# A change to a kernel

A Trainium2 kernel in Tile. Each change is traced through the code before it is run; then its result is given, and at the end why.

## The inputs

From the reference program:

~~~python
D_MODEL = 1024
BATCH = 1
SEQ = 256
DEPTH = 1
HEAD_DIM = 64
N_GROUPS = 4
GROUP_WIDTH = D_MODEL // N_GROUPS
H_FOX = GROUP_WIDTH // HEAD_DIM
H_DIFF = GROUP_WIDTH // HEAD_DIM
DIFF_QK_DIM = HEAD_DIM // 2
H_DSA = GROUP_WIDTH // HEAD_DIM
H_IDX = 4
D_IDX = 64
K_SEL_MAX = 256
CONV_CH = GROUP_WIDTH
CONV_WIDTH = 31
Q_BLOCK = 128
NUM_BUCKETS = 32
MAX_DISTANCE = 128
N_BIAS_HEADS = H_DIFF + H_DSA
N_EXPERTS = 32
TOP_K = 4
D_FF = D_MODEL
SWIGLU_LIMIT = 7.0
SWIGLU_ALPHA = 1.702
FORGET_BIAS_INIT = 4.0
DEEPNORM_ALPHA = (2 * DEPTH) ** 0.25
DEEPNORM_BETA = (8 * DEPTH) ** -0.25
LN_EPS = 1e-5
IN_WIDTHS = (GROUP_WIDTH, GROUP_WIDTH, GROUP_WIDTH, H_FOX,
             GROUP_WIDTH, GROUP_WIDTH, GROUP_WIDTH,
             GROUP_WIDTH, GROUP_WIDTH, GROUP_WIDTH, H_IDX * D_IDX, D_IDX, H_IDX,
             2 * CONV_CH)
N_IN = sum(IN_WIDTHS)
SPLIT_POINTS = tuple(sum(IN_WIDTHS[:i + 1]) for i in range(len(IN_WIDTHS) - 1))
V_SLOTS = (2, 6, 9)
F_SLOT = 3
~~~

The reference program's inputs, by name, type and shape:

~~~text
x: float32 [1, 256, 1024]
rel_bias: float32 [32, 8]
w_in: float32 [1, 1024, 3144]
forget_b: float32 [1, 4]
diff_lambda: float32 [1, 4, 32]
diff_norm_g: float32 [1, 64]
conv_w: float32 [1, 31, 256]
conv_b: float32 [1, 256]
conv_ln_g: float32 [1, 256]
conv_ln_b: float32 [1, 256]
w_out: float32 [1, 1024, 1024]
ln1_g: float32 [1, 1024]
ln1_b: float32 [1, 1024]
router_w: float32 [1, 1024, 32]
router_b: float32 [1, 32]
w_gu: float32 [1, 32, 1024, 2048]
b_gu: float32 [1, 32, 2048]
w_down: float32 [1, 32, 1024, 1024]
b_down: float32 [1, 32, 1024]
ln2_g: float32 [1, 1024]
ln2_b: float32 [1, 1024]
~~~

## The kernel

This version passes the check below. Parts that the changes do not touch are left out, as marked.

~~~python
import math
from contextlib import ExitStack
import numpy as np
import concourse.bass as bass
import concourse.tile as tile
from concourse import mybir
from concourse.bass import ds
import concourse._compat as _compat
def _warn_once_fixed(msg, *args, **kwargs):
    pass
_compat.warn_once_per_call_stack = _warn_once_fixed
_compat.log.warn_once_per_call_stack = _warn_once_fixed
try:
    bass.log.warn_once_per_call_stack = _warn_once_fixed
except Exception:
    pass
F32 = mybir.dt.float32
F32R = mybir.dt.float32r
I32 = mybir.dt.int32
AF = mybir.ActivationFunctionType
OP = mybir.AluOpType
AX = mybir.AxisListType
PSUM = bass.MemoryType.PSUM
PE, DVE, ACT, SP = (mybir.EngineType.PE, mybir.EngineType.DVE, mybir.EngineType.Activation,
                    mybir.EngineType.SP)
L, D, E, SLOTS = 256, 1024, 32, 32
ALPHA = 2 ** 0.25
EPS = 1e-5
LAMBDA_INIT = 0.8 - 0.6 * math.exp(0.0)
NEG = -1e30
BIG = 3e38
RING = 16
SLOT = 2048
KEEP = 6
CT = 16
WARM = 8
WARM3 = 8
WARM4 = 2
_W = (256, 256, 256, 4, 256, 256, 256, 256, 256, 256, 256, 64, 4, 512)
_N = ("fq", "fk", "fv", "ff", "dq", "dk", "dv", "sq", "sk", "sv", "iq", "ik", "iw", "cu")
_OFF = {n: (sum(_W[:i]), w) for i, (n, w) in enumerate(zip(_N, _W))}
CHUNKS = (("iq",), ("ik", "iw", "ff"), ("cu", 0), ("cu", 1), ("dq",), ("dk",), ("dv",), ("sq",), ("sk",), ("sv",),
          ("fq",), ("fk",), ("fv",))
def _cols(c):
    if len(c) == 2:
        o = _OFF[c[0]][0] + 256 * c[1]
        return [(o, 256)]
    return [_OFF[n] for n in c]
CW = [sum(w for _, w in _cols(c)) for c in CHUNKS]
NWI = len(CHUNKS)
_STAY = [("ident", 128), ("ones", 128), ("strict", 128), ("iota", 128), ("krow", 32), ("kcol", 2), ("sigma", 32),
         ("rep", 128), ("qmask", 4), ("half", 1), ("g1", 8), ("b1", 8)]
_FIRST = [("tri", 128), ("tri1", 128), ("causal", 256), ("hmask", 2), ("fb", 4), ("rb", 32), ("lam", 128), ("dng", 1),
          ("cw", 62), ("cb", 2), ("clg", 2), ("clb", 2), ("rw", 256)]
PK, PKW = {}, []
# ... lines 56 to 61 left out
_ORDER = [(0,), (13, 17, 21, 25), (1,), (5, 12), (14, 18, 22, 26), (2,), (6, 11), (15, 19, 23, 27), (3,), (7, 10),
          (16, 20, 24, 28), (4,), (8, 9), (29, 30, 31)]
SIGMA = [r for b in _ORDER for r in b]
BATCHES, HOME, BATCH = [], [], []
# ... lines 66 to 69 left out
NPASS = [-(-min(L, 4 * L // max(1, _r)) // 32) for _r in SIGMA]
NR = RING + 1
TAIL = 3
def _buckets():
    n = np.arange(L)
    nf = np.maximum(n, 1).astype(np.float32)
    large = 16 + (np.log(nf / np.float32(16)) / np.float32(math.log(128 / 16)) * np.float32(16)).astype(np.int32)
    return np.where(n < 16, n, np.minimum(large, 31))
def layout(x, rel_bias, w_in, forget_b, diff_lambda, diff_norm_g, conv_w, conv_b, conv_ln_g, conv_ln_b,
           w_out, ln1_g, ln1_b, router_w, router_b, w_gu, b_gu, w_down, b_down, ln2_g, ln2_b):
    f = np.float32
    A = {}
# ... lines 82 to 97 left out
    P = {}
# ... lines 99 to 117 left out
    P["dng"] = np.tile(diff_norm_g[0], 2)[:, None]
# ... lines 119 to 131 left out
def body(ctx, tc, nc, A, out):
    pk_p = ctx.enter_context(tc.tile_pool(name="pk", bufs=1))
    ring = ctx.enter_context(tc.tile_pool(name="ring", bufs=1))
    ps = ctx.enter_context(tc.tile_pool(name="ps", bufs=1, space=PSUM))
# ... lines 136 to 138 left out
    V, S, T, G = nc.vector, nc.scalar, nc.tensor, nc.gpsimd
    def bank(tag, shape, name=None):
        return ps.tile(shape, F32, name=name or tag, tag=tag)
# ... lines 142 to 144 left out
    def slot(name="s", stay=False):
        i = free_slots.pop(0)
        t = fixed.get(i)
        if t is None:
            t = ring.tile([128, SLOT], F32, name=f"{name}{len(where)}", tag=f"w{i}")
            if stay:
                fixed[i] = t
        where[id(t)] = i, t
        return t
    def prefetch(keep, most=32):
        while len(free_slots) > keep and len(tiles) < min(len(srcs), most):
            src, w = srcs[len(tiles)]
            t = slot("w", len(tiles) >= NWI + 4)
            nc.sync.dma_start(t[:, :w], src)
            tiles.append(t)
    def free(*ts, keep=KEEP):
        free_slots.extend(where[id(t)][0] for t in ts)
        prefetch(keep)
    pk = [pk_p.tile([128, PKW[0]], F32, name="pk0")]
    def par(n, m=None):
        i, o, w = PK[n]
        return pk[i][:, o:o + (m or w)]
    ident = par("ident")
    bgs = [pk_p.tile([128, 512], F32, name=f"bg{i}") for i in range(2)]
    bd = pk_p.tile([128, 256], F32, name="bd")
    R1 = pk_p.tile([128, 2, 32], F32, name="R1")
    gates = pk_p.tile([128, 2, 32], F32, name="gates")
    fe = ExitStack()
    fp = fe.enter_context(tc.tile_pool(name="fe", bufs=1))
    fw = fe.enter_context(tc.tile_pool(name="few", bufs=2))
    xt = fp.tile([128, 8, L], F32, name="xt", tag="xt")
    xhl = [slot(), slot()]
    xh, xl = [t.rearrange("p (k n) -> p k n", k=8) for t in xhl]
    t5 = fp.tile([128, 8, L], F32, name="t5", tag="t5")
# ... lines 179 to 183 left out
    pk.append(fp.tile([128, PKW[1]], F32, name="pk1"))
# ... lines 185 to 190 left out
    def warm(tag, n, t=ident):
        p = bank(tag, [128, 128], "warm")
        for _ in range(n):
            T.matmul(p, t, t, start=True, stop=True)
    zero = fp.tile([128, 128], F32, name="zero", tag="sg")
    V.memset(zero, 0.0)
    warm("b7", WARM, zero)
    def rsqrt(t):
        G.tensor_tensor(t, t, par("half").to_broadcast(list(t.shape)), op=OP.pow)
    def R(t):
        return t.bitcast(F32R)
    def split(hi, lo, src):
        S.activation(R(hi), src, AF.Copy)
        V.tensor_tensor(R(lo), src, hi, op=OP.subtract)
    def mm3(o, l, r, first, last):
        for i, (x, y) in enumerate(((0, 0), (0, 1), (1, 0))):
            T.matmul(o, R(l[x]), R(r[y]), start=first and i == 0, stop=last and i == 2)
# ... lines 208 to 210 left out
    def view(t, c):
        return t[:, :8 * CW[c] if c < NWI else SLOT].rearrange("p (k n) -> p k n", k=8 if c < NWI else 2)
    def prep_hi(c):
        hi[c] = [slot("h")]
        S.activation(R(view(hi[c][0], c)), view(tiles[c], c), AF.Copy)
    def prep_lo(c, eng=V):
        hi[c].append(slot("l"))
        W[c] = [view(t, c) for t in hi[c]]
        eng.tensor_tensor(R(W[c][1]), view(tiles[c], c), W[c][0], op=OP.subtract)
        free(tiles[c], keep=KEEP)
    def prep(c, eng=V):
        prep_hi(c)
        prep_lo(c, eng)
    def prep_halves(c):
        hi[c] = [slot("h"), slot("l")]
        src, *W[c] = [view(t, c) for t in (tiles[c], *hi[c])]
        for k in (0, 4):
            split(*[w[:, k:k + 4] for w in (*W[c], src)])
        free(tiles[c], keep=KEEP)
    def done(c, keep=KEEP):
        free(*hi.get(c, [tiles[c]]), keep=keep)
    def projT(c, tag, rows=(128, 128)):
        p = bank(tag, [128, len(rows), L], "pj")
        for b, n in enumerate(rows):
            for k in range(8):
                o = slice(b * 128, b * 128 + n)
                if c in W:
                    mm3(p[:n, b], [w[:, k, o] for w in W[c]], (xh[:, k], xl[:, k]), k == 0, k == 7)
                else:
                    T.matmul(p[:n, b], view(tiles[c], c)[:, k, o], xt[:, k], start=k == 0, stop=k == 7)
        return p
    def projR(c, p, tbs=(0, 1)):
        for tb in tbs:
            s = slice(tb * 128, tb * 128 + 128)
            for k in range(8):
                mm3(p[:, tb], (xh[:, k, s], xl[:, k, s]), [w[:, k] for w in W[c]], k == 0, k == 7)
    def evac(name, p, scale=1.0, tag=None):
        t = fp.tile([128, 2, 256], F32, name=name, tag=tag or name)
        S.activation(t, p, AF.Copy, scale=scale)
        return t
    mx = fp.tile([128, 4, 2, 4], F32, name="mx")
    sm = fp.tile([128, 4, 2, 4], F32, name="sm")
    def soft(gi, qb, srcs_, biases):
        kl = 128 * (qb + 1)
        Pt = fw.tile([128, 4, L], F32, name="Pt", tag="Pt", bufs=3)
        m = mx[:, gi, qb]
        s = sm[:, gi, qb]
        for i in range(4):
            V.tensor_tensor_reduce(Pt[:, i, :kl], srcs_[i], biases[i], 1.0, -BIG, OP.add, OP.max, m[:, i:i + 1])
        V.tensor_scalar(m, m, -1.0, None, op0=OP.mult)
        for i in range(4):
            S.activation(Pt[:, i, :kl], Pt[:, i, :kl], AF.Exp, bias=m[:, i:i + 1], accum_out=s[:, i:i + 1])
        return Pt, s
    def soft64(gi, qb, pp, biasf):
        return soft(gi, qb, [pp(h) for h in range(4)], [biasf(h) for h in range(4)])
    def norm64(Ps, qb):
        kl = 128 * (qb + 1)
        Pt, s = Ps
        V.reciprocal(s, s)
        for h in range(4):
            V.tensor_scalar(Pt[:, h, :kl], Pt[:, h, :kl], s[:, h:h + 1], None, op0=OP.mult)
        return Pt
    def scores64(q, k, qb, tags, extra=None):
        kl = 128 * (qb + 1)
        p = [bank(t, [128, 2, kl], "sc") for t in tags]
        for h in range(4):
            r = slice(64 * (h % 2), 64 * (h % 2) + 64)
            T.matmul(p[h % 2][:, h // 2], q[r, h // 2, qb * 128:qb * 128 + 128], k[r, h // 2, :kl], start=True,
                     stop=extra is None)
            if extra is not None:
                extra(p[h % 2][:, h // 2], h, qb)
        return lambda h: p[h % 2][:, h // 2]
# ... lines 283 to 295 left out
    def pt_tile():
        t = slot()
        return t, t[:, :1536].rearrange("p (h b n) -> p h b n", h=4, b=3)
    def pv(PT, v, tag):
        py = bank(tag, [128, 2, L], "py")
        for h in range(4):
            r = slice(64 * (h % 2), 64 * (h % 2) + 64)
            T.matmul(py[r, h // 2], v[:, 0, 64 * h:64 * h + 64], PT[:, h, 0:2], start=True, stop=False)
            T.matmul(py[r, h // 2, 128:], v[:, 1, 64 * h:64 * h + 64], PT[:, h, 2], start=False, stop=True)
        return py
# ... lines 306 to 313 left out
    iq = fp.tile([128, 2, L], F32, name="iq", tag="q1")
# ... lines 315 to 318 left out
    ik = fp.tile([128, L], F32, name="ik")
    iwT = fp.tile([8, L], F32, name="iwT")
# ... lines 321 to 327 left out
    for tb in range(2):
# ... lines 329 to 336 left out
    rwg = fp.tile([128, 2, 8, 32], F32, name="rwg")
# ... lines 338 to 341 left out
    iw16 = fp.tile([128, 2, 4], F32, name="iw16")
    lf = fp.tile([128, 2, 4], F32, name="lf")
    V.tensor_scalar(iw16, p[:, :, 0:4], 1.0 / 16, None, op0=OP.mult)
    V.tensor_tensor(lf, p[:, :, 4:8], par("fb")[:, None, :].to_broadcast([128, 2, 4]), op=OP.add)
    rsum = fp.tile([128, 2, 32], F32, name="rsum")
    V.tensor_reduce(rsum, rwg.rearrange("p i k e -> p i e k"), AX.X, OP.add)
    rel = pk_p.tile([128, 2, 2, L], F32, name="rel", tag="z")
    rel0 = fp.tile([128, 2, 2, 128], F32, name="rel0", tag="q2")
# ... lines 350 to 354 left out
    for qb, r in ((1, rel), (0, rel0)):
        kl = 128 * (qb + 1)
        sc = fp.tile([128, L], F32, name=f"isc{qb}")[:, :kl]
# ... lines 358 to 362 left out
    def topk(qb, r0, r1):
        sc = isc[qb]
        for r in range(r0, r1):
            m8 = fw.tile([128, 8], F32, name="m8", tag="m8")
            V.max(m8, sc)
            V.match_replace(sc, m8, sc, -BIG)
        if r1 == 8:
            V.tensor_scalar(sc, sc, -2e38, NEG, op0=OP.is_gt, op1=OP.mult)
    prep_hi(5)
    lt = fp.tile([128, 2, 32], F32, name="lt")
    lam4 = par("lam").rearrange("p (a b c) -> p a b c", a=2, b=2)
    V.tensor_tensor(lt, lam4[:, :, 0], lam4[:, :, 1], op=OP.mult)
    ls = fp.tile([128, 2], F32, name="ls")
    V.tensor_reduce(ls, lt, AX.X, OP.add)
    nlf = fp.tile([128, 2, 4], F32, name="nlf")
# ... lines 378 to 381 left out
    S.activation(lf, lf, AF.Ln, bias=1.0)
# ... lines 383 to 385 left out
    cga = fp.tile([128, 2, 30 + L], F32, name="cga", tag="cga")
    G.memset(cga[:, :, :30], 0.0)
    sg = fp.tile([128, 2, L], F32, name="sg", tag="sg")
    S.activation(sg, pg, AF.Sigmoid)
    V.tensor_tensor(cga[:, :, 30:], pa, sg, op=OP.mult)
    cv = [fp.tile([128, 2, L], F32, name=f"cv{i}") for i in range(2)]
    cw = par("cw").rearrange("p (b j) -> p b j", b=2)
    prod = fp.tile([128, 2, L], F32, name="prod", tag="sg")
    def conv_pool(j0, j1):
        for j in range(j0, j1):
            o = prod if j else cv[0]
            G.tensor_tensor(o, cga[:, :, j:j + L], cw[:, :, j:j + 1].to_broadcast([128, 2, L]), op=OP.mult)
            if j:
                G.tensor_tensor(cv[0], cv[0], prod, op=OP.add)
    def conv_vec(j0, j1):
        for j in range(j0, j1):
            for b in range(2):
                x, w = cga[:, b, j:j + L], cw[:, b, j:j + 1]
                if j == CT:
                    V.tensor_scalar(cv[1][:, b], x, w, par("cb")[:, b:b + 1], op0=OP.mult, op1=OP.add)
                else:
                    V.scalar_tensor_tensor(cv[1][:, b], x, w, cv[1][:, b], op0=OP.mult, op1=OP.add)
# ... lines 408 to 410 left out
    nlam = fp.tile([128, 1], F32, name="nlam")
    V.tensor_tensor(nlam, ls[:, 1:2], ls[:, 0:1], op=OP.subtract)
    V.tensor_scalar(nlam, nlam, -LAMBDA_INIT, None, op0=OP.add)
    dng = fp.tile([128, 1], F32, name="dng")
# ... lines 415 to 424 left out
    def scores_diff(qb):
        kl = 128 * (qb + 1)
        p = [bank(f"b{2 + a}", [128, 2, kl], "ds") for a in range(4)]
        for hp in range(2):
            for a in range(4):
                r = slice(32 * a, 32 * a + 32)
                T.matmul(p[a][:, hp], dq[r, hp, qb * 128:qb * 128 + 128], dk[r, hp, :kl], start=True, stop=True)
        return p
    def soft_diff(ds_, qb, hp):
        kl = 128 * (qb + 1)
        return soft(1 + 2 * hp, qb, [ds_[a][:, hp] for a in range(4)],
                    [t5[:, 2 * hp + a // 2, L - kl:] for a in range(4)])
    Pdt = slot()
    Pd = [Pdt[:, 512 * qb:512 + 1024 * qb].rearrange("p (h n) -> p h n", h=4) for qb in range(2)]
    def norm_diff(Ps, qb, hp):
        kl = 128 * (qb + 1)
        Pt, s = Ps
        V.reciprocal(s, s)
        s2 = s.rearrange("p (h m) -> p h m", m=2)[:, :, 1]
        V.tensor_scalar(s2, s2, nlam, None, op0=OP.mult)
        for j in range(2):
            d = Pd[qb][:, 2 * hp + j]
            V.tensor_scalar(d, Pt[:, 2 * j, :kl], s[:, 2 * j:2 * j + 1], None, op0=OP.mult)
            V.scalar_tensor_tensor(d, Pt[:, 2 * j + 1, :kl], s[:, 2 * j + 1:2 * j + 2], d, op0=OP.mult, op1=OP.add)
# ... lines 449 to 459 left out
    dbias = [fp.tile([128, 4, 128], F32, name="dbias0"), t5[:, 4:8]]
# ... lines 461 to 506 left out
    py = pv(PT, dv, "b5")
    free(Pdt, PTt)
    y2 = fp.tile([128, 2, L], F32, name="y2", tag="sg")
# ... lines 510 to 516 left out
    rms = fp.tile([128, 8], F32, name="rms")
# ... lines 518 to 526 left out
    rs = fp.tile([128, 2, 32], F32, name="rsx")
# ... lines 528 to 531 left out
    def decay(o, h, qb):
        T.matmul(o, nlf[:, 0, h:h + 1].to_broadcast([128, 128]), triw[:, :128 * (qb + 1)], start=False, stop=qb == 0)
        if qb:
            T.matmul(o[:, 128:], nlf[:, 1, h:h + 1].to_broadcast([128, 128]), tri, start=False, stop=True)
    f1 = scores64(fq, fk, 1, ("b2", "b3"), decay)
    rx = fp.tile([128, 8, 64], F32, name="rx", tag="q1")
# ... lines 538 to 552 left out
    V.scalar_tensor_tensor(y2, py, dng, y2, op0=OP.mult, op1=OP.mult)
# ... lines 554 to 558 left out
    xs = fp.tile([128, 2, D], F32, name="xs", tag="xt")
    nc.scalar.dma_start(xs, A["xs"])
    mix = [[bank(f"b{t}", [128, 512], "mix") for t in ts] for ts in ((0, 5), (1, 3))]
    def out_proj(c, k0, tbs=(0, 1)):
        w = W[NWI + c]
        for tb in tbs:
            for k in range(2):
                y = [t[:, k0 + k, tb * 128:tb * 128 + 128] for t in (yh, yl)]
                for n in range(2):
                    mm3(mix[tb][n], y, [t[:, k, n * 512:n * 512 + 512] for t in w], c == 0 and k == 0, c == 3 and k == 1)
        if 1 in tbs:
            done(NWI + c, 4)
# ... lines 571 to 577 left out
    cz = fp.tile([128, 2, 2, 128], F32, name="cz", tag="q2")
    pc = bank("b6", [128, 2, 2, 128], "pc")
    for tb in range(2):
        for b in range(2):
            T.transpose(pc[:, tb, b], cv[0][:, b, tb * 128:tb * 128 + 128], ident)
    st = fp.tile([128, 2, 6], F32, name="st", tag="st")
    mv = fp.tile([128, 2, 2], F32, name="mv", tag="mv")
    for tb in range(2):
        V.bn_stats(st[:, tb], pc[:, tb].rearrange("p a b -> p (a b)"))
    for tb in range(2):
# ... lines 588 to 590 left out
    for tb in range(2):
# ... lines 592 to 597 left out
    for tb in range(2):
        for b in range(2):
            T.transpose(pz[:, b, tb], cz[:, tb, b], ident)
    cl = fp.tile([128, 2, L], F32, name="cl", tag="k2")
    cs = fp.tile([128, 2, L], F32, name="cs", tag="cga")
# ... lines 603 to 607 left out
    V.tensor_tensor(cl, cl, cs, op=OP.mult)
    split(yh[:, 6:8], yl[:, 6:8], cl)
    prep_lo(16)
    bg = fp.tile([128, 512], F32, name="bg", tag="cga")
    nc.sync.dma_start(bg, A["bg"])
    out_proj(1, 4, (1,))
    py = pv(PT, fv, "b4")
# ... lines 615 to 621 left out
    def layernorm_stats(v):
        st = pk_p.tile([128, 2, 6], F32, name="lst", tag="lst")
        mv = pk_p.tile([128, 3], F32, name="lmv", tag="lmv", bufs=2)
        for n in range(2):
            V.bn_stats(st[:, n], v[:, n * 512:n * 512 + 512])
        V.bn_aggr(mv[:, 0:2], st)
        V.tensor_scalar(mv[:, 1:2], mv[:, 1:2], EPS, None, op0=OP.add)
        rsqrt(mv[:, 1:2])
        return mv
    z = pk_p.tile([128, 2, D], F32, name="z", tag="z")
    zT = fp.tile([128, 8, L], F32, name="zT", tag="t5")
    pl = [bank(t, [128, 32], "pl") for t in ("b4", "b6")]
    lg = pk_p.tile([128, 2, 36], F32, name="lg")
    lr = fp.tile([128, 2, 36], F32, name="lr")
    lb = fp.tile([128, 2, 32], F32, name="lb")
    m8 = pk_p.tile([128, 2, 8], F32, name="rm8")
    m4 = fp.tile([128, 2, 8], F32, name="rm4")
    sel = pk_p.tile([128, 2, 32], F32, name="sel")
    gs = pk_p.tile([128, 2], F32, name="gs")
    nm = pk_p.tile([128, 4], F32, name="nm")
# ... lines 642 to 644 left out
    def residual(tb):
        for n in range(2):
            o = z[:, tb, n * 512:n * 512 + 512]
            V.scalar_tensor_tensor(o, xs[:, tb, n * 512:n * 512 + 512], ALPHA, mix[tb][n], op0=OP.mult, op1=OP.add)
    def z_trans(tb):
        for g in range(2):
            p = bank(("b2", "b7")[g], [128, 4, 128], "zt")
            for a in range(4):
                k = 4 * g + a
                T.transpose(p[:, a], z[:, tb, k * 128:k * 128 + 128], ident)
            S.activation(zT[:, 4 * g:4 * g + 4, tb * 128:tb * 128 + 128], p, AF.Copy)
    def logits(tb):
        for k in range(8):
            T.matmul(pl[tb], zT[:, k, tb * 128:tb * 128 + 128], rwg[:, 0, k], start=k == 0, stop=k == 7)
    def normalize(tb):
        mv = mvs[tb]
        V.scalar_tensor_tensor(nm[:, tb:tb + 1], mv[:, 0:1], -1.0, mv[:, 1:2], op0=OP.mult, op1=OP.mult)
        V.scalar_tensor_tensor(lb[:, tb], rs[:, 0], nm[:, tb:tb + 1], rs[:, 1], op0=OP.mult, op1=OP.add)
        S.activation(z[:, tb], z[:, tb], AF.Identity, bias=nm[:, tb:tb + 1], scale=mv[:, 1:2])
    def choose(tb):
        V.scalar_tensor_tensor(lg[:, tb, :32], pl[tb], mvs[tb][:, 1:2], lb[:, tb], op0=OP.mult, op1=OP.add)
        V.max(m8[:, tb], lg[:, tb, :32])
        V.tensor_copy(m4[:, tb, :4], m8[:, tb, :4])
        V.match_replace(lr[:, tb], m4[:, tb], lg[:, tb], -BIG)
        V.tensor_scalar(sel[:, tb], lr[:, tb, :32], -2e38, None, op0=OP.is_lt)
# ... lines 670 to 675 left out
    for tb in range(2):
        logits(tb)
    for tb in range(2):
        normalize(tb)
    warm("b0", WARM3)
    for tb in range(2):
        choose(tb)
    V.tensor_scalar(nm[:, 2:4], m8[:, :, 0], -1.0, None, op0=OP.mult)
    for tb in range(2):
        S.activation(gates[:, tb], lg[:, tb, :32], AF.Exp, bias=nm[:, 2 + tb:3 + tb])
    fe.close()
    mo = ctx.enter_context(tc.tile_pool(name="mo", bufs=1))
    iota = par("iota")
    def one(name, *shape, dt=F32):
        return mo.tile([128, *shape], dt, name=name)
# ... lines 691 to 696 left out
    gp = one("gp", 2, E + 1)
    cnt = mo.tile([1, E], I32, name="cnt")
    eid = mo.tile([1, E], I32, name="eid")
    kr = mo.tile([32, E], F32, name="kr")
    kc = mo.tile([32, 3], F32, name="kc")
    perm = mo.tile([32, E], F32, name="perm")
    XGs = [one(f"XG{i}", 8, 4 * SLOTS) for i in range(2)]
    P = one("P", 2, 4, SLOTS)
    PG = one("PG", 2, 2, 4, SLOTS)
# ... lines 706 to 708 left out
    Px = one("Px", 2, 4, SLOTS)
    PGx = one("PGx", 2, 2, 4, SLOTS)
# ... lines 711 to 720 left out
    def gather_mm(X, P, p, k0, nk):
        for a in range(nk):
            k = k0 + a
            for tb in range(2):
                i = X.matmul(p[:, a], z[:, tb, k * 128:k * 128 + 128], P[:, tb], start=tb == 0, stop=tb == 1)
        return i
    def gather_ev(X, p, XG, k0, nk):
        for a in range(nk):
            k = k0 + a
            i = X.tensor_scalar(XG[:, k], p[:, a], par("g1")[:, k:k + 1], par("b1")[:, k:k + 1], op0=OP.mult, op1=OP.add)
        return i
    def order():
        pr_ = bank("b0", [32, E], "kr")
        pc_ = bank("b5", [32, 1], "kc")
        for tb in range(2):
            T.matmul(pr_, par("ones")[:, 0:32], sel[:, tb], start=tb == 0, stop=tb == 1)
        for tb in range(2):
# ... lines 738 to 751 left out
        for tb in range(2):
# ... lines 753 to 759 left out
        def transposed(src, tT, tag):
            p = po[tag] = bank(tag, [128, L], "oT")
            for tb in range(2):
                T.transpose(p[0:32, tb * 128:tb * 128 + 128], src[:, tb], ident)
            S.activation(tT, p[0:32], AF.Copy)
        def permuted(tT, tag):
            p = po[tag][:, 0:2 * E].rearrange("p (t e) -> p t e", t=2)
            for tb in range(2):
                T.matmul(p[:, tb], tT[:, tb * 128:tb * 128 + 128], perm, start=True, stop=True)
            return p
# ... lines 770 to 787 left out
        V.tensor_copy(gp[:, :, :E], pG)
    G.tensor_tensor(R(sels[0]).rearrange("p (q s) -> p q s", q=4), par("qmask")[:, :, None].to_broadcast([128, 4, SLOTS]),
                    par("rep")[:, 0:1, None].to_broadcast([128, 4, SLOTS]), op=OP.mult)
    order()
    pb_ = [bank(f"b{i}", [128, 512], "moe") for i in range(8)]
    e0 = tiles[NWI + 4:]
    assert len(e0) == 12 and len(free_slots) >= 3
    queue = [(where[id(t)][1], None) for t in e0]
    while free_slots:
        queue.append((slot("w", True), None))
    queue += [(fixed[RING], None), (rest, "rest")]
    assert len(queue) == NR and len({id(t) for t, _ in queue}) == NR
    slots, n_used = {}, {id(t): 0 for t, _ in queue}
    for e in range(E):
        for c in range(12):
            t, before = queue.pop(0)
            n_used[id(t)] += e > 0
            slots[e, c] = t, before, n_used[id(t)]
            queue.append((t, (e, c)))
        if e == E - TAIL - 1:
            g2b2, g2b2_before = queue.pop(0)
            n_used[id(g2b2)] += 1
            g2b2_n = n_used[id(g2b2)]
    def sem(name, n=None):
        if n is None:
            return tc.alloc_semaphore(name)
        return [tc.alloc_semaphore(f"{name}{i}") for i in range(n)]
    slot_sem = {i: s for i, s in zip(n_used, sem("slot", NR))}
    FREE, READY, READYA, HT = sem("free", 8), sem("ready", 8), sem("readya", 8), sem("ht", 8)
    REL, REL11 = sem("rel"), sem("rel11")
    GC, SG, HH, VV = sem("gc"), sem("sg"), sem("hh"), sem("vv")
    PP, PPX, PGR, PGRX = [sem(n) for n in ("pp", "ppx", "pgr", "pgrx")]
    SEL, ACC, FIN, RS, RSD, OUT, DONE = [sem(n) for n in ("sel", "acc", "fin", "rs", "rsd", "out", "done")]
    def take(X, s, n=1):
        X.wait_ge(s, n).then_inc(s, -n)
    def released(X, before):
        if before == "rest":
            X.wait_ge(ACC, 4)
        elif before:
            e, c = before
            if c == 11:
                X.wait_ge(REL11, e + 1)
            else:
                X.wait_ge(REL, 11 * e + c + 1)
    def gu_bank(e, p):
        return e % 2 if p == 0 else p + 1 if p < 7 else (e + 1) % 2
    def first_of(e):
        return e == BATCHES[BATCH[e]][0]
    def last_of(e):
        return e == BATCHES[BATCH[e]][-1]
    def program(X, kind):
        t_, v_, s_ = kind == "PE", kind == "DVE", kind == "ACT"
        compute = t_ or v_ or s_
        counts = {}
        def count(e):
            if e not in counts:
                counts[e] = X.value_load(cnt[:, e:e + 1], min_val=0, max_val=L)
            return counts[e]
        def more(e, p):
            return X.If(count(e) > p * SLOTS)
        def xg(e, p, k):
            h = HOME[e]
            if p < h:
                g = BATCHES[BATCH[e]].index(e) * h + p
                return XGs[BATCH[e] % 2][:, k, SLOTS * g:SLOTS * g + SLOTS]
            b, g = divmod(p - h, 4)
            return XGx[b][:, k, SLOTS * g:SLOTS * g + SLOTS]
        def group(e, p):
            h = HOME[e]
            return BATCHES[BATCH[e]].index(e) * h + p if p < h else (p - h) % 4
        def bias(e, p):
            if t_:
                b = gu_bank(e, p)
                if e:
                    X.wait_ge(SEL, e)
                take(X, FREE[b])
                for i, w in enumerate(bgs):
                    X.matmul(pb_[b], R(sels[e % 4]), R(w), start=i == 0, stop=False, skip_group_check=True)
        def up(e, p, ks):
            if not t_:
                return
            gu = pb_[gu_bank(e, p)]
            for k in ks:
                t, _, use = slots[e, k]
                if use:
                    X.wait_ge(slot_sem[id(t)], 16 * use)
                w = t.rearrange("p (q n) -> p q n", q=4)
                for q in range(4):
                    i = X.matmul(gu[32 * q:32 * q + 32], xg(e, p, k), w[:, q], start=False, stop=k == 7,
                                 skip_group_check=True)
                if k == 7:
                    i.then_inc(READY[gu_bank(e, p)])
                elif p == 0:
                    i.then_inc(REL)
        def act(e, p):
            b = gu_bank(e, p)
            g, u = pb_[b][:, 0:256], pb_[b][:, 256:512]
            h = hs[p % 2]
            if v_:
                take(X, READY[b])
                X.tensor_scalar(gc, g, 7.0, None, op0=OP.min).then_inc(GC)
                X.tensor_scalar(u, u, 7.0, -7.0, op0=OP.min, op1=OP.max).then_inc(VV)
                take(X, VV)
                X.scalar_tensor_tensor(u, u, 1.0, gc, op0=OP.add, op1=OP.mult).then_inc(VV)
                take(X, SG)
                take(X, VV)
                X.tensor_tensor(h, h, u, op=OP.mult).then_inc(HH)
            if s_:
                take(X, GC)
                X.activation(h, gc, AF.Sigmoid, scale=1.702).then_inc(SG)
        def h_trans(e, p):
            b = gu_bank(e, p)
            q = pb_[b][:, 0:256].rearrange("p (a b) -> p a b", a=2)
            if t_:
                take(X, HH)
                for j in range(2):
                    i = X.transpose(q[:, j], hs[p % 2][:, j * 128:j * 128 + 128], ident)
                    i.then_inc(READYA[b]) if j else p == 0 and i.then_inc(REL)
            if s_:
                take(X, READYA[b])
                X.activation(hT8[:, p], q, AF.Copy).then_inc(HT[p])
        def down(e, p, cs):
            if not t_:
                return
            b = gu_bank(e, p)
            y, rot = pb_[b][:, 256:512], group(e, p)
            if cs[0] == 8:
                take(X, HT[p])
            for c in cs:
                t, _, use = slots[e, c]
                if use:
                    X.wait_ge(slot_sem[id(t)], 16 * use)
                j = (c - 8) // 2
                for q in (c % 2 * 2, c % 2 * 2 + 1):
                    w = t.rearrange("p (c n) -> p c n", c=2)[:, q % 2]
                    for n in range(4):
                        o = 32 * ((n + rot) % 4)
                        i = X.matmul(y[o:o + 32], hT8[:, p, j, 32 * q:32 * q + 32], w[:, n * 256:n * 256 + 256],
                                     start=(j == 0 and q == 0), stop=(j == 1 and q == 3), skip_group_check=True)
                if c == 11:
                    i.then_inc(READY[b])
                elif p == 0:
                    i.then_inc(REL)
        def evacuate(e, p):
            if not v_:
                return
            b = gu_bank(e, p)
            y, rot = pb_[b][:, 256:512], group(e, p)
            dst = ys if p < HOME[e] else ysx[(p - HOME[e]) // 4]
            take(X, READY[b])
            for c in range(4):
                o = 32 * ((c + rot) % 4)
                i = X.tensor_copy(dst[o:o + 32, c], y[o:o + 32])
                if c == 0 and p == 0:
                    i.then_inc(REL11)
            i.then_inc(FREE[b])
        def nested(e, f, p=1, end=8):
            if p < min(NPASS[e], end):
                with more(e, p):
                    f(p)
                    nested(e, f, p + 1, end)
        def start_batch(i):
            if v_:
                m = BATCHES[i]
                h = HOME[m[0]]
                X.drain()
                for tb in range(2):
                    o = P[:, tb].rearrange("p (m a) b -> p m (a b)", m=4 // h)
                    j = X.tensor_tensor(o, iota[:, None, :SLOTS * h].to_broadcast([128, 4 // h, SLOTS * h]),
                                        Rp[:, tb, m[0]:m[0] + 4 // h, None].to_broadcast([128, 4 // h, SLOTS * h]),
                                        op=OP.is_equal)
                j.then_inc(PP)
        def start_gates(i):
            if v_:
                m = BATCHES[i]
                h = HOME[m[0]]
                for tb in range(2):
                    o = P[:, tb].rearrange("p (m a) b -> p m (a b)", m=4 // h)
                    for a in range(2):
                        j = X.tensor_tensor(PG[:, tb, a].rearrange("p (m a) b -> p m (a b)", m=4 // h), o,
                                            gp[:, tb, m[0]:m[0] + 4 // h, None].to_broadcast([128, 4 // h, SLOTS * h]),
                                            op=OP.mult)
                j.then_inc(PGR)
        def there(*banks):
            if t_:
                for b in banks:
                    X.wait_ge(FREE[b], 1)
        def gather(src, dst, k0):
            b = 6 + k0 // 4
            p = pb_[b].rearrange("p (a s) -> p a s", a=4)
            if t_:
                take(X, FREE[b])
                gather_mm(X, src.rearrange("p t a b -> p t (a b)"), p, k0, 4).then_inc(READY[b])
            if v_:
                take(X, READY[b])
                gather_ev(X, p, dst, k0, 4).then_inc(FREE[b])
        def gates_T(src, dst, n0):
            b = 6 + n0 // 2
            p = pb_[b].rearrange("p (a s) -> p a s", a=4)
            if t_:
                take(X, FREE[b])
                f = src.rearrange("p t r a b -> p t (r a b)")
                for a in range(2):
                    s = 32 * ((4 - n0 - a) % 4)
                    for tb in range(2):
                        i = X.transpose(p[:, 2 * a + tb], f[:, tb, s:s + 128], ident)
                i.then_inc(READYA[b])
            if s_:
                take(X, READYA[b])
                X.activation(dst[:, 2 * n0:2 * n0 + 4], p, AF.Copy).then_inc(FREE[b])
# ... lines 998 to 1011 left out
        def scatter_all(g, y):
            for tb in range(2):
                for m in range(2):
                    scatter(g, y, tb, m)
        def b_down():
            if t_:
                take(X, FREE[6])
                X.matmul(pb_[6][:, 0:L], par("rep")[0:32], gT[0:32], start=True, stop=True).then_inc(READYA[6])
            if s_:
                take(X, READYA[6])
                X.activation(gT, pb_[6][:, 0:L], AF.Copy).then_inc(FREE[6])
            for tb in range(2):
                for q in range(4):
                    b = 6 + q % 2
                    p = pb_[b][:, 0:256]
                    if t_:
                        take(X, FREE[b])
                        g = slice(32 * q, 32 * q + 32)
                        X.matmul(p, gT[g, tb * 128:tb * 128 + 128], bd[g], start=True, stop=True).then_inc(READY[b])
                    if v_:
                        take(X, READY[b])
                        o = acc[:, tb, q * 256:q * 256 + 256]
                        X.tensor_tensor(o, o, p, op=OP.add).then_inc(FREE[b])
        def one_hot_x(e, b):
            p = HOME[e] + 4 * b
            for tb in range(2):
                j = X.tensor_scalar(Px[:, tb].rearrange("p a b -> p (a b)"), iota, float(p * SLOTS), Rp[:, tb, e:e + 1],
                                    op0=OP.add, op1=OP.is_equal)
            return j
        def gather_x(e, b=0):
            if HOME[e] + 4 * b < NPASS[e] and not s_:
                with more(e, HOME[e] + 4 * b):
                    if v_:
                        one_hot_x(e, b).then_inc(PPX)
                    if t_:
                        take(X, PPX)
                    for k0 in (0, 4):
                        gather(Px, XGx[b], k0)
                    there(6, 7)
                    gather_x(e, b + 1)
        def scatter_x(e, b=0):
            if HOME[e] + 4 * b < NPASS[e]:
                with more(e, HOME[e] + 4 * b):
                    if v_:
                        one_hot_x(e, b)
                        X.drain()
                        for tb in range(2):
                            j = X.tensor_scalar(PGx[:, tb], Px[:, tb, None].to_broadcast([128, 2, 4, SLOTS]),
                                                gp[:, tb, e:e + 1], None, op0=OP.mult)
                        j.then_inc(PGRX)
                    if t_:
                        take(X, PGRX)
                    for n0 in (0, 2):
                        gates_T(PGx, pgTx, n0)
                    scatter_all(pgTx, ysx[b])
                    scatter_x(e, b + 1)
        def scatter_before(e):
            if first_of(e) and BATCH[e]:
                there((e - 1) % 2)
                scatter_all(pgT, ys)
        def fill(e):
            i = BATCH[e]
            if first_of(e):
                if t_:
                    take(X, PGR)
                for n0 in (0, 2):
                    gates_T(PG, pgT, n0)
            if e == 4:
                b_down()
            if last_of(e) and i + 1 < len(BATCHES):
                if t_:
                    take(X, PP)
                for k0 in (0, 4):
                    gather(P, XGs[(i + 1) % 2], k0)
        def place(e):
            np_, h, i = NPASS[e], HOME[e], BATCH[e]
            if compute:
                count(e)
            if first_of(e):
                start_gates(i)
            if last_of(e) and i + 1 < len(BATCHES):
                start_batch(i + 1)
            if i and first_of(e):
                there(6, 7)
            if compute:
                gather_x(e)
            early = e and NPASS[e - 1] <= 5
            for ks in ((0, 1), (2, 3)):
                def part(p):
                    if ks[0] == 0:
                        bias(e, p)
                    up(e, p, ks)
                if t_:
                    nested(e, part)
                    if ks[0] == 0 and not early:
                        bias(e, 0)
                    up(e, 0, ks)
            if compute and np_ > 1:
                with more(e, 1):
                    for p in range(np_ - 1, 1, -1):
                        with more(e, p):
                            up(e, p, range(4, 8))
                            act(e, p)
                            if p + 1 < np_:
                                with more(e, p + 1):
                                    h_trans(e, p + 1)
                    up(e, 1, range(4, 8))
                    act(e, 1)
                    if np_ > 2:
                        with more(e, 2):
                            h_trans(e, 2)
            up(e, 0, range(4, 8))
            act(e, 0)
            if compute and np_ > 1:
                with more(e, 1):
                    h_trans(e, 1)
            if compute:
                if np_ > 5:
                    with X.If(count(e) <= 5 * SLOTS):
                        scatter_before(e)
                        fill(e)
                else:
                    scatter_before(e)
                    fill(e)
            h_trans(e, 0)
            if np_ <= 5 and e + 1 < E:
                bias(e + 1, 0)
            for cs in ((8, 9), (10, 11)):
                if t_:
                    nested(e, lambda p: down(e, p, cs))
                    down(e, 0, cs)
            if v_:
                nested(e, lambda p: evacuate(e, p), h)
            if np_ > 5 and first_of(e) and BATCH[e] and not s_ and compute:
                with more(e, 5):
                    scatter_before(e)
            if v_:
                nested(e, lambda p: evacuate(e, p), 1, h)
                evacuate(e, 0)
            if compute:
                if np_ > h:
                    scatter_x(e)
                if np_ > 5:
                    with more(e, 5):
                        fill(e)
        def places(e):
            if e < E - TAIL:
                return
            with X.If(count(e) > 0):
                place(e)
                if e + 1 < E:
                    places(e + 1)
        if t_:
            for b in range(8):
                X.sem_inc(FREE[b], 1)
        if compute:
            for e in range(E - TAIL):
                place(e)
            places(E - TAIL)
        if kind == "POOL":
            for tb in range(2):
                X.tensor_tensor(acc[:, tb], z[:, tb], res[:, 0], op=OP.mult).then_inc(ACC)
            for tb in range(2):
                X.wait_ge(ACC, tb + 1)
                X.tensor_tensor(acc[:, tb], acc[:, tb], res[:, 1], op=OP.add).then_inc(ACC)
            for e in range(1, E):
                if e >= 4:
                    X.wait_ge(REL, 11 * (e - 4) + 2)
                X.tensor_copy(R(sels[e % 4]).rearrange("p (q s) -> p q s", q=4),
                              sel_q[:, :, e:e + 1].to_broadcast([128, 4, SLOTS])).then_inc(SEL)
        if kind == "SP":
            def load(e, x, cs=range(12)):
                for c in cs:
                    t, before, _ = slots[e, c]
                    released(X, before)
                    X.dma_start(t, A["we"][ds(x, 1), c].rearrange("o p n -> p (o n)")).then_inc(slot_sem[id(t)], 16)
            def expert(e):
                return X.value_load(eid[:, e:e + 1], min_val=0, max_val=E - 1)
            def loads(e):
                with X.If(X.value_load(cnt[:, e:e + 1], min_val=0, max_val=L) > 0):
                    load(e, expert(e))
                    if e + 1 < E:
                        loads(e + 1)
            for e in range(1, E - TAIL):
                load(e, expert(e))
            released(X, g2b2_before)
            X.dma_start(g2b2, A["rows"][1:2].to_broadcast([128, SLOT])).then_inc(slot_sem[id(g2b2)], 16)
            loads(E - TAIL)
        if v_:
            X.drain().then_inc(FIN)
        if t_:
            X.wait_ge(FIN, 1)
        g2, b2 = g2b2[:, 0:D], g2b2[:, D:]
        if compute:
            scatter_all(pgT, ys)
        if v_:
            X.wait_ge(slot_sem[id(g2b2)], 16 * g2b2_n)
            st, mv = lst, lmv
            X.drain()
            for tb in range(2):
                for m in range(2):
                    X.bn_stats(st[:, tb, m], acc[:, tb, m * 512:m * 512 + 512])
                X.drain()
                X.bn_aggr(mv[:, tb], st[:, tb])
                X.drain()
                X.tensor_scalar(mv[:, tb, 1:2], mv[:, tb, 1:2], EPS, None, op0=OP.add).then_inc(RS)
            for tb in range(2):
                X.scalar_tensor_tensor(acc[:, tb], acc[:, tb], mv[:, tb, 0:1], g2, op0=OP.subtract, op1=OP.mult)
                X.drain()
                X.wait_ge(RSD, tb + 1)
                X.scalar_tensor_tensor(acc[:, tb], acc[:, tb], mv[:, tb, 1:2], b2, op0=OP.mult, op1=OP.add).then_inc(OUT)
        if kind == "POOL":
            for tb in range(2):
                X.wait_ge(RS, tb + 1)
                X.tensor_tensor(lmv[:, tb, 1:2], lmv[:, tb, 1:2], par("half"), op=OP.pow).then_inc(RSD)
        if kind == "SP":
            for tb in range(2):
                X.wait_ge(OUT, tb + 1)
                X.dma_start(out[0, tb * 128:tb * 128 + 128], acc[:, tb]).then_inc(DONE, 16)
            X.wait_ge(DONE, 32)
    lst = one("lst", 2, 2, 6)
    lmv = one("lmv", 2, 2)
    manual.close()
    with tc.tile_critical():
        with nc.Block(no_gpsimd_drain=True) as block:
            for dec, kind in ((block.sync, "SP"), (block.tensor, "PE"), (block.vector, "DVE"), (block.scalar, "ACT"),
                              (block.gpsimd, "POOL")):
                dec(lambda X, kind=kind: program(X, kind))
_OUTS = [((1, L, D), "float32")]
def kernel(**inputs):
# ... lines 1242 to 1244 left out
    arrays = layout(**{n: np.asarray(a) for n, a in inputs.items()})
    nc = _bacc.Bacc("TRN2", target_bir_lowering=False, num_devices=1)
    A = {}
    feed = {}
    for n, a in arrays.items():
        feed[f"in_{n}_dram"] = a
        A[n] = nc.dram_tensor(f"in_{n}_dram", a.shape, mybir.dt.from_np(a.dtype), kind="ExternalInput").ap()
    out = nc.dram_tensor("out_0_dram", _OUTS[0][0], F32, kind="ExternalOutput").ap()
    with _tile.TileContext(nc) as tc:
        with ExitStack() as ctx:
            body(ctx, tc, nc, A, out)
    r = _run(nc, [feed], core_ids=[0])
    return r.results[0]["out_0_dram"]
~~~

## The check

Each version is built for the chip and then run in the instruction-level simulator with its race detector on. The run must end, and the outputs must be finite and agree with the reference within bounds. A version can fail by a data race, a semaphore race, a deadlock, NaN or inf, wrong values, a read of memory that it has not written, or a refusal by the build. The simulator fills memory that was never written with NaN and refuses most reads of bytes that still belong to an earlier tile. Tile gives a tile its slot at its first write; tiles of one tag take their slots in the order in which the code first writes them, while other ready work may be reordered; a deadlock over slots is found when the kernel is built. The race detector takes semaphore waits and drains, with what follows from them, as order. Queue order serves between TensorE's matmuls and transposes, except in the row-tile case below; on another engine it does not order a compute instruction's write after an earlier compute instruction's read, whatever the distance. It also counts as data races, when nothing orders them, two engines on one PSUM bank and 32-partition quadrant, reads included; two matmuls from different row tiles of one tiling mode into one bank and quadrant; and two Pool instructions in which different Q7 cores both read or both write the same 16 partitions, the cores being counted from each operand's start partition. A wait on an engine's compute instruction covers its earlier compute instructions. Most reads of SBUF or PSUM bytes last written under another tensor's name are refused, padding included.

## Change 1, to the kernel above

~~~diff
--- before.py
+++ after.py
@@ -816,7 +816,7 @@
     FREE, READY, READYA, HT = sem("free", 8), sem("ready", 8), sem("readya", 8), sem("ht", 8)
     REL, REL11 = sem("rel"), sem("rel11")
     GC, SG, HH, VV = sem("gc"), sem("sg"), sem("hh"), sem("vv")
-    PP, PPX, PGR, PGRX = [sem(n) for n in ("pp", "ppx", "pgr", "pgrx")]
+    PP, PPX, PGR, PGRX, YX = [sem(n) for n in ("pp", "ppx", "pgr", "pgrx", "yx")]
     SEL, ACC, FIN, RS, RSD, OUT, DONE = [sem(n) for n in ("sel", "acc", "fin", "rs", "rsd", "out", "done")]
     def take(X, s, n=1):
         X.wait_ge(s, n).then_inc(s, -n)
@@ -838,13 +838,34 @@
     def program(X, kind):
         t_, v_, s_ = kind == "PE", kind == "DVE", kind == "ACT"
         compute = t_ or v_ or s_
-        counts = {}
+        counts, behind = {}, []
         def count(e):
             if e not in counts:
                 counts[e] = X.value_load(cnt[:, e:e + 1], min_val=0, max_val=L)
             return counts[e]
         def more(e, p):
             return X.If(count(e) > p * SLOTS)
+        def either(e, near, far):
+            name, here = f"{kind}{e}", nc.cur_bb
+            X.br_cmp(count(e), HOME[e] * SLOTS, name + "_few", name + "_many", "IS_LE")
+            nc.switch_bb(name + "_few", parent=here)
+            near()
+            X.br(name + "_end")
+            def there_():
+                nc.switch_bb(name + "_many", parent=here)
+                far()
+                X.br(name + "_end")
+            behind.append((name + "_many", there_))
+            nc.switch_bb(name + "_end", parent=here)
+        def put_behind():
+            here = nc.cur_bb
+            X.br_cmp(count(0), L + 1, f"{kind}_c0", f"{kind}_done", "IS_EQ")
+            for i, (name, _) in enumerate(behind):
+                nc.switch_bb(f"{kind}_c{i}", parent=here)
+                X.br_cmp(count(0), L + 2 + i, name, f"{kind}_c{i + 1}" if i + 1 < len(behind) else f"{kind}_done", "IS_EQ")
+            for _, f in behind:
+                f()
+            nc.switch_bb(f"{kind}_done", parent=here)
         def xg(e, p, k):
             h = HOME[e]
             if p < h:
@@ -941,11 +962,11 @@
                 if c == 0 and p == 0:
                     i.then_inc(REL11)
             i.then_inc(FREE[b])
-        def nested(e, f, p=1, end=8):
-            if p < min(NPASS[e], end):
+        def nested(e, f, end, p=1):
+            if p < end:
                 with more(e, p):
                     f(p)
-                    nested(e, f, p + 1, end)
+                    nested(e, f, end, p + 1)
         def start_batch(i):
             if v_:
                 m = BATCHES[i]
@@ -1049,20 +1070,25 @@
                         gather(Px, XGx[b], k0)
                     there(6, 7)
                     gather_x(e, b + 1)
+        def gates_x(e, b):
+            if v_:
+                one_hot_x(e, b)
+                X.drain()
+                for tb in range(2):
+                    j = X.tensor_scalar(PGx[:, tb], Px[:, tb, None].to_broadcast([128, 2, 4, SLOTS]),
+                                        gp[:, tb, e:e + 1], None, op0=OP.mult)
+                j.then_inc(PGRX)
         def scatter_x(e, b=0):
             if HOME[e] + 4 * b < NPASS[e]:
                 with more(e, HOME[e] + 4 * b):
-                    if v_:
-                        one_hot_x(e, b)
-                        X.drain()
-                        for tb in range(2):
-                            j = X.tensor_scalar(PGx[:, tb], Px[:, tb, None].to_broadcast([128, 2, 4, SLOTS]),
-                                                gp[:, tb, e:e + 1], None, op0=OP.mult)
-                        j.then_inc(PGRX)
+                    if b:
+                        gates_x(e, b)
                     if t_:
                         take(X, PGRX)
                     for n0 in (0, 2):
                         gates_T(PGx, pgTx, n0)
+                    if t_ and not b:
+                        take(X, YX)
                     scatter_all(pgTx, ysx[b])
                     scatter_x(e, b + 1)
         def scatter_before(e):
@@ -1083,8 +1109,8 @@
                     take(X, PP)
                 for k0 in (0, 4):
                     gather(P, XGs[(i + 1) % 2], k0)
-        def place(e):
-            np_, h, i = NPASS[e], HOME[e], BATCH[e]
+        def place(e, inline=True):
+            i = BATCH[e]
             if compute:
                 count(e)
             if first_of(e):
@@ -1093,78 +1119,89 @@
                 start_batch(i + 1)
             if i and first_of(e):
                 there(6, 7)
-            if compute:
+            if compute and inline:
+                either(e, lambda: passes(e, HOME[e]), lambda: passes(e, NPASS[e]))
+            elif compute:
+                with more(e, HOME[e]):
+                    passes(e, NPASS[e])
+                with X.Else():
+                    passes(e, HOME[e])
+        def passes(e, end):
+            h = HOME[e]
+            if end > h:
                 gather_x(e)
-            early = e and NPASS[e - 1] <= 5
+                gates_x(e, 0)
             for ks in ((0, 1), (2, 3)):
                 def part(p):
                     if ks[0] == 0:
                         bias(e, p)
                     up(e, p, ks)
                 if t_:
-                    nested(e, part)
-                    if ks[0] == 0 and not early:
-                        bias(e, 0)
+                    nested(e, part, end)
                     up(e, 0, ks)
-            if compute and np_ > 1:
+            if end > 1:
                 with more(e, 1):
-                    for p in range(np_ - 1, 1, -1):
+                    for p in range(end - 1, 1, -1):
                         with more(e, p):
                             up(e, p, range(4, 8))
                             act(e, p)
-                            if p + 1 < np_:
+                            if p + 1 < end:
                                 with more(e, p + 1):
                                     h_trans(e, p + 1)
                     up(e, 1, range(4, 8))
                     act(e, 1)
-                    if np_ > 2:
+                    if end > 2:
                         with more(e, 2):
                             h_trans(e, 2)
             up(e, 0, range(4, 8))
             act(e, 0)
-            if compute and np_ > 1:
+            if end > 1:
                 with more(e, 1):
                     h_trans(e, 1)
-            if compute:
-                if np_ > 5:
-                    with X.If(count(e) <= 5 * SLOTS):
-                        scatter_before(e)
-                        fill(e)
-                else:
+            if end > 5:
+                with X.If(count(e) <= 5 * SLOTS):
                     scatter_before(e)
                     fill(e)
+            else:
+                scatter_before(e)
+                fill(e)
             h_trans(e, 0)
-            if np_ <= 5 and e + 1 < E:
+            if end <= 5 and e + 1 < E:
                 bias(e + 1, 0)
             for cs in ((8, 9), (10, 11)):
                 if t_:
-                    nested(e, lambda p: down(e, p, cs))
+                    nested(e, lambda p: down(e, p, cs), end)
                     down(e, 0, cs)
             if v_:
-                nested(e, lambda p: evacuate(e, p), h)
-            if np_ > 5 and first_of(e) and BATCH[e] and not s_ and compute:
+                nested(e, lambda p: evacuate(e, p), end, h)
+                if end > h:
+                    with more(e, h):
+                        X.drain().then_inc(YX)
+            if end > 5 and first_of(e) and BATCH[e] and not s_:
                 with more(e, 5):
                     scatter_before(e)
             if v_:
-                nested(e, lambda p: evacuate(e, p), 1, h)
+                nested(e, lambda p: evacuate(e, p), h)
                 evacuate(e, 0)
-            if compute:
-                if np_ > h:
-                    scatter_x(e)
-                if np_ > 5:
-                    with more(e, 5):
-                        fill(e)
+            if end > 5 and e + 1 < E:
+                bias(e + 1, 0)
+            if end > h:
+                scatter_x(e)
+            if end > 5:
+                with more(e, 5):
+                    fill(e)
         def places(e):
             if e < E - TAIL:
                 return
             with X.If(count(e) > 0):
-                place(e)
+                place(e, False)
                 if e + 1 < E:
                     places(e + 1)
         if t_:
             for b in range(8):
                 X.sem_inc(FREE[b], 1)
         if compute:
+            bias(0, 0)
             for e in range(E - TAIL):
                 place(e)
             places(E - TAIL)
@@ -1229,6 +1266,8 @@
                 X.wait_ge(OUT, tb + 1)
                 X.dma_start(out[0, tb * 128:tb * 128 + 128], acc[:, tb]).then_inc(DONE, 16)
             X.wait_ge(DONE, 32)
+        if compute:
+            put_behind()
     lst = one("lst", 2, 2, 6)
     lmv = one("lmv", 2, 2)
     manual.close()
~~~

### Trace

1. The hunks, in order.
- Hunk 1 adds the semaphore `YX`.
- Hunk 2 adds `either` (blocks `_few`, `_many`, `_end`) and `put_behind` (branch chain, deferred `_many` bodies); it touches `cnt` registers.
- Hunk 3 makes `end` a required argument of `nested`.
- Hunk 4 moves the VectorE part of `scatter_x` into `gates_x` (`Px`, `PGx`, `PGRX`) and adds `take(X, YX)` on TensorE.
- Hunk 5 splits `place` into `place` and `passes(e, end)`, calls `gates_x(e, 0)` after `gather_x(e)`, drops `early`, adds `X.drain().then_inc(YX)` and a late `bias(e + 1, 0)`; it touches all `FREE` banks, `ys`, `ysx`.
- Hunk 6 adds `bias(0, 0)` and `place(e, False)` for the tail.
- Hunk 7 calls `put_behind()`.

2. Partly left out: `HOME`/`BATCHES`, `scatter`, `order`, the allocation of `ysx`, `XGx`, `pgTx`. From `m=4 // h` and `_ORDER`, batches of 1, 2 and 4 experts fit h = 4, 2, 1. `NPASS` is ceil(min(256, 1024/r)/32): rank 0 to 4 give 8, rank 5 gives 6, rank 6 gives 6 (170/32), corrected: 1024//5 = 204 gives 7, 1024//6 = 170 gives 6, rank 13 gives 78, so 3; rank 31 gives 33, so 2. NPASS exceeds h throughout. The mean count is 1024/32 = 32, so ranks near 13 with h = 1 plausibly exceed 32 tokens and take the far path.

3. Control flow. Near runs when count ≤ 32h, with `end = h`; `nested` needs passes 1..h-1 only, `end > h` is false, and `end <= 5` holds. Far runs with `end = NPASS[e]` and jumps back to `_end`. In `put_behind`, `count(0) == L + 1` is never true given `max_val=L`, so each engine goes to `_done`. `counts` holds every e from `place`, so the deferred bodies use registers loaded before the branch. The closures capture `e`, `name`, `here` per call. All three compute engines read the same `cnt`, so they branch alike. Whether the builder accepts the block layout is not stated by the Trainium skill.

4. Is `bias(e + 1, 0)` run exactly once? With `end <= 5` it runs after `h_trans(e, 0)`, with `end > 5` after `down`; one of the two always. In the tail the old code also issued it when the next expert is skipped (NPASS ≤ 5 there). Bank (e+1)%2 is `gu_bank(e, 7)` when 8 passes run; `take(FREE[b])` waits for `evacuate(e, 7)`, which VectorE issues without needing later TensorE work. The old order had this bias after `scatter_x` and the late `fill`; those use banks 6 and 7 as printed, and `scatter` is unseen. `wait_ge(SEL, e + 1)` needs `REL ≥ 11(e-3)+2`, long met. No cycle appears.

5. With `end > 5`, count > 160, `first_of(e)` and a nonzero `BATCH[e]`: TensorE runs `scatter_before(e)` late, containing `there((e - 1) % 2)`, the same bank as (e+1)%2. The new bias is written after it in program order, so `wait_ge(FREE, 1)` precedes the take. With count ≤ 160 the call is earlier still. That closes.

6. `there((e - 1) % 2)` in ordinary trips: expert e-1 used that bank for pass 0, `evacuate(e-1, 0)` increments FREE, TensorE waits in `scatter_before(e)`, then `bias(e + 1, 0)` takes it. Unchanged order.

7. The moved `gates_x(e, 0)` on VectorE. It starts with `one_hot_x(e, 0)`, which writes `Px`. The previous accesses to `Px` are in `gather_x(e)`: VectorE writes it (`.then_inc(PPX)`), TensorE takes PPX and reads it in `gather_mm`, incrementing `READY[6]`, `READY[7]`. VectorE runs `take(X, READY[b])` for both before `gather_ev`. So TensorE's reads of `Px` are complete before the rewrite, and since TensorE took PPX from the earlier write's completion, write after write is ordered transitively. With b = 1 in the recursion the same chain holds. An older VectorE read of `Px` (an earlier `gates_x`) ends in `PGRX`, taken by TensorE before later READY increments.

8. `PGx` write. Earlier readers: TensorE transposes in `gates_T(PGx, ...)` of an earlier expert. A later TensorE instruction increments READY in `gather`, which VectorE takes in `gather_x(e)`; a wait on an engine's compute instruction covers its earlier compute instructions. `gather_x(e)` always runs its b = 0 body in far, because count > 32h. `X.drain()` stands between the `Px` write and its read. `gp` is written in `order()`.

9. `PGRX` count. Far path: one increment at the start, unconditional, and one take in `scatter_x(e, 0)` under `more(e, h)`, true in far. For b = 1: VectorE `gates_x(e, 1)` follows `scatter_all` of b = 0, as before, and writes `PGx` after TensorE's transposes; `scatter` is unseen, and the pattern of `b_down` (TensorE READY, VectorE take) suggests the link, as in the old recursion. The second increment then comes after the first take. Values run 1, 0, 1, 0.

10. What went with the moved block? The old drain and `PGRX` ordered everything VectorE did before `scatter_x`, for TensorE: the `ysx` copies, `evacuate(e, 0)` and passes below h. Now `YX` comes from a drain after `nested(evacuate, end, h)`, so it covers all `ysx` writes, for b = 0 and 1. TensorE takes YX before `scatter_all(pgTx, ysx[0])`. One increment, one take per far expert; a next increment needs `READY` from the next expert's `down`, after the take. That closes the `ysx` read.

11. Does `gates_T` before `take(YX)` touch busy banks? Banks 6 and 7 are passes 5 and 6, both ≥ h. `gates_T` begins with `take(X, FREE[b])`, which waits on `evacuate`'s increment. Is the FREE increment a single candidate? With count > 160, `bias(e, 5)` took FREE[6], evacuate restores it to 1; late `scatter_before` takes and restores it, then `gates_T` takes. Each take has one outstanding increment.

12. Is anything lost for `evacuate(e, 0)` and passes below h, which write `ys`? TensorE reads `ys` in `scatter_before` of the next batch's first expert, after `there((e - 1) % 2)`, which waits on the last copy of `evacuate(e-1, 0)` and so covers earlier VectorE copies. For non-overflowing experts no drain ever existed there, and this wait is the closing line. Banks 2 to 4 of those passes are retaken through FREE.

13. VectorE neighbours. `acc` updates in `scatter_x` formerly followed the drain. Earlier `acc` updates on VectorE come from `scatter_before`/`b_down` and from `scatter_x` of earlier experts; the YX drain follows them when count ≤ 160. With count > 160, `first_of` and a nonzero `BATCH[e]`, late `scatter_before` updates `acc` after the YX drain, then `scatter_x` updates it again. VectorE's FREE increments from those updates are taken by TensorE in `gates_T` on banks 6 and 7, if `scatter` uses them as `b_down` does, before the next READY. This needs an expert above 160 tokens, five times the mean.

14. `PG`/`P`/`XGs` handling in `start_gates`, `start_batch`, `fill` keeps its order; `there(6, 7)` is kept. ScalarE skips `gather_x` and `gates_x` bodies and branches alike in `scatter_x`.

15. Weighing. No printed line yields a fault. The riskiest new access is TensorE's read of `ysx[0]` without the late `PGRX`, closed by `X.drain().then_inc(YX)` with `take(X, YX)`; next is the early rewrite of `Px`, closed by `take(X, READY[b])` in `gather`. The remaining risk lies in the builder's handling of out-of-line blocks and registers. The version should pass.

Verdict before the run: it passes the check (chance of passing: 72 in 100).

### Result

The version passed the check. It also gave the right result on a Trainium2 chip.

## Why change 1 passed

A near version read memory that it had not written, or went out of bounds:

~~~text
RuntimeError: Attempt to read data for psum tensor moe_1686 (id: 80) accessed memory that's potentially conflicting with
  - oT_1654 (line 141, 
~~~

From that version to this one:

~~~diff
--- before.py
+++ after.py
@@ -817,5 +817,5 @@
     REL, REL11 = sem("rel"), sem("rel11")
     GC, SG, HH, VV = sem("gc"), sem("sg"), sem("hh"), sem("vv")
-    PP, PPX, PGR, PGRX = [sem(n) for n in ("pp", "ppx", "pgr", "pgrx")]
+    PP, PPX, PGR, PGRX, YX = [sem(n) for n in ("pp", "ppx", "pgr", "pgrx", "yx")]
     SEL, ACC, FIN, RS, RSD, OUT, DONE = [sem(n) for n in ("sel", "acc", "fin", "rs", "rsd", "out", "done")]
     def take(X, s, n=1):
@@ -967,5 +967,5 @@
                 with more(e, p):
                     f(p)
-                    nested(e, f, p + 1, end)
+                    nested(e, f, end, p + 1)
         def start_batch(i):
             if v_:
@@ -1088,4 +1088,6 @@
                     for n0 in (0, 2):
                         gates_T(PGx, pgTx, n0)
+                    if t_ and not b:
+                        take(X, YX)
                     scatter_all(pgTx, ysx[b])
                     scatter_x(e, b + 1)
@@ -1173,4 +1175,7 @@
             if v_:
                 nested(e, lambda p: evacuate(e, p), end, h)
+                if end > h:
+                    with more(e, h):
+                        X.drain().then_inc(YX)
             if end > 5 and first_of(e) and BATCH[e] and not s_:
                 with more(e, 5):
~~~

The weak place was `nested`. Its signature became `nested(e, f, end, p=1)`, so the recursive call had to change with it: `nested(e, f, end, p + 1)`. The old `nested(e, f, p + 1, end)` was right under the old order `p=1, end=8`.

The near version kept the old call under the new signature. After `f(1)` the recursion gets `end` = 2 and `p` = 4 or 8 for e = 0, so `p < end` fails and it stops. Passes 2 and above lose `bias(e, p)`, the only `start=True` write of the up projection (`start=i == 0`), with its `take(X, FREE[b])`, and lose k = 0 to 3.

The loop `for p in range(end - 1, 1, -1)` does not use `nested`. With count > 64 it still runs `up(e, p, range(4, 8))` with `start=False`; pass 2 uses bank 3. The Trainium skill, "PSUM — Partial Sum Buffer", states that such a matmul adds to the old data where the written-bit is set. The check refuses most reads of bytes last written under another name, here `moe_1686` over `oT_1654`. The message names no instruction and the `oT` tag is left out, so this matmul is the likely reader. On a chip those sums would be wrong, and an expert with h of 2 or 4 and more than 32h tokens could hang: `evacuate(e, h)` still runs and waits in `take(X, READY[b])` for a `down(e, h)` that was dropped too (not run).

The trace in hindsight. Step 1 misplaces some lines: the fifth hunk changes only the head of `place`, and the split into `passes` with its lines stands in the sixth. Step 2 corrected "rank 5 gives 6" to 7 (204/32 rounded up). Steps 3 to 6 (branches agree, one `bias(e + 1, 0)` per expert) and 7 to 10 (`Px`, `PGRX`, `YX`) carried the forecast. The trace never ran the recursion of `nested` with numbers: step 1 only noted that `end` became required, and step 15 ranked other places as riskiest.

The result settles that the builder accepts the out-of-line blocks. Step 2 inferred `HOME` and guessed at counts; steps 4, 9 and 13 rested on the left-out `scatter`. No message shows whether any count exceeded 160, so step 13 stays open.

To carry over. When a change reorders a helper's parameters, bind every call by hand, the recursive one included, and list the passes it then emits. For each pass, check that the `start=True` matmul still precedes the `start=False` ones in its bank.
